# A change to a kernel

A Trainium2 kernel in Tile. Each change is traced through the code before it is run; then its result is given, and at the end why.

## The inputs

From the reference program:

~~~python
D_MODEL = 1024
BATCH = 1
SEQ = 512
DEPTH = 1
GRID_W = 64
CTX_LEN = 256
N_HEADS = 8
N_KV_HEADS = 2
HEAD_DIM = 128
ATTN_DIM = N_HEADS * HEAD_DIM
KV_DIM = N_KV_HEADS * HEAD_DIM
Q_BLOCK = 128
ROPE_THETA = 10000.0
ROPE_AXIS_DIM = HEAD_DIM // 2
SSM_DIM = 512
SSM_GROUP = 16
N_SSM_GROUPS = SSM_DIM // SSM_GROUP
SSM_STATE = 64
N_DIRECTIONS = 2
DT_MIN = 1e-3
DT_MAX = 1e-1
N_BRANCHES = 2
Q_END = ATTN_DIM
K_END = Q_END + KV_DIM
V_END = K_END + KV_DIM
U_END = V_END + SSM_DIM
D_IN = U_END + N_BRANCHES * D_MODEL
D_FF = 2816
CONV_W = 3
N_MOD = 6
EPS = 1e-6
kernel_name = 'hybrid_s5_gqa_convffn_dit_prefix'
~~~

The reference program's inputs, by name, type and shape:

~~~text
x: float32 [1, 512, 1024]
c: float32 [1, 1024]
ctx: float32 [1, 256, 1024]
c_ctx: float32 [1024]
w_mod: float32 [1, 1024, 6144]
b_mod: float32 [1, 6144]
norm1_w: float32 [1, 1024]
norm2_w: float32 [1, 1024]
w_in: float32 [1, 1024, 4096]
q_norm_w: float32 [1, 128]
k_norm_w: float32 [1, 128]
w_attn_br: float32 [1, 1024, 1024]
ssm_lambda_re: float32 [1, 2, 32, 64]
ssm_lambda_im: float32 [1, 2, 32, 64]
ssm_log_dt: float32 [1, 2, 32]
ssm_b_re: float32 [1, 2, 32, 64, 16]
ssm_b_im: float32 [1, 2, 32, 64, 16]
ssm_c_re: float32 [1, 2, 32, 16, 64]
ssm_c_im: float32 [1, 2, 32, 16, 64]
ssm_d: float32 [1, 512]
w_glu: float32 [1, 512, 2048]
w_out: float32 [1, 1024, 1024]
w_up: float32 [1, 1024, 5632]
conv_w: float32 [1, 3, 5632]
conv_b: float32 [1, 5632]
w_down: float32 [1, 2816, 1024]
final_norm_w: float32 [1024]
~~~

## The kernel

This version passes the check below.

~~~python
import math
from contextlib import ExitStack
import concourse.bass as bass
import concourse.tile as tile
from concourse import mybir
from concourse._compat import with_exitstack
F32 = mybir.dt.float32
F32R = mybir.dt.float32r
AF = mybir.ActivationFunctionType
OP = mybir.AluOpType
AX = mybir.AxisListType
D = 1024
KT = 8
L = 512
LC = 256
HEADS = 8
KVH = 2
HD = 128
REP = HEADS // KVH
NKEY = LC + L
NJ = 22
EPS = 1e-6
T2, K8, WR = 10, 13, 2
MAGIC = 12582912.0
TWO_PI = 2.0 * math.pi
TWO_PI_LO = 6.283185005187988
PI_LO = 3.1415925025939941
C1 = 6.28125
C2 = 0.0019350051879882812
C3 = TWO_PI - C1 - C2
PV_BMOD, PV_N1, PV_N2, PV_FN = 0, 48, 56, 64
PV_QK, PV_C, PV_CW, PV_CB = 72, 76, 92, 224
PV_N = 268
CS_ID, CS_KA, CS_KB = 0, 128, 128 + 104
CS_N = 128 + 104 + 128
SEC = 208
@with_exitstack
def hybrid_layer_kernel(ctx: ExitStack, tc: tile.TileContext, io, out):
    nc = tc.nc
    V, A, G, T, S = nc.vector, nc.scalar, nc.gpsimd, nc.tensor, nc.sync
    sb = ctx.enter_context(tc.tile_pool(name="sb", bufs=1))
    phase = ExitStack()
    scr = phase.enter_context(tc.tile_pool(name="ssm", bufs=1))
    def tz(shape, tag, bufs=1, dt=F32):
        return tl(shape, tag, bufs, dt, scr)
    pp = ctx.enter_context(tc.tile_pool(name="pp", bufs=1, space=bass.MemoryType.PSUM))
    def tl(shape, tag, bufs=1, dt=F32, pool=None):
        return (pool or sb).tile([128] + list(shape), dt, tag=tag, name=tag, bufs=bufs)
    def t2(n=512, dt=F32):
        return tl([n], "t2", T2, dt)
    def k8(shape, dt=F32):
        return tl(shape, "k8", K8, dt)
    def rows(n=512, dt=F32R, alloc=None):
        t = [(alloc or k8)([4, n], dt) for _ in range(2)]
        return [t[i // 4][:, i % 4] for i in range(8)]
    def bank(name="ps"):
        return pp.tile([128, 512], F32, tag="a", name=name, bufs=4)
    def bank2(name="ps2"):
        return pp.tile([128, 2, 512], F32, tag="s", name=name, bufs=2)
    def f(x):
        return x.bitcast(F32)
    def mm(ps, l, r, start, stop):
        return T.matmul(ps, l, r, start=start, stop=stop)
    def mm3(ps, l, r, start, stop):
        mm(ps, l[0], r[0], start, False)
        mm(ps, l[0], r[1], False, False)
        mm(ps, l[1], r[0], False, stop)
    def split(src, hi, lo):
        A.copy(hi, src)
        V.tensor_tensor(lo, src, f(hi), op=OP.subtract)
    def weight(src, shape, tags="w", raw=WR, bufs=2):
        r = tl(shape, tags + "r", raw)
        S.dma_start(r, src)
        h, l = tl(shape, tags + "h", bufs, F32R), tl(shape, tags + "l", bufs, F32R)
        split(r, h, l)
        return h, l
    def ap_of(base, dims, part=None):
        return bass.AP(tensor=base.tensor, offset=base.offset, ap=[base.ap[0]] + dims)
    pv = tl([PV_N], "pv")
    S.dma_start(pv, io["pv"])
    sp = tl([96], "sp")
    S.dma_start(sp, io["sp"])
    sd = sb.tile([32, 16], F32, tag="sd", name="sd")
    cst = tl([CS_N], "cst")
    S.dma_start(cst, io["cst"])
    S.dma_start(sd, io["sd"])
    ident = cst[:, CS_ID:CS_ID + 128]
    ones = tl([128], "ones")
    G.memset(ones, 1.0)
    cc = tl([8], "cc")
    for i, val in enumerate([EPS, EPS * HD, 0.5 * math.pi]):
        G.memset(cc[:, i:i + 1], val)
    eps, eps_hd, half_pi = cc[:, 0:1], cc[:, 1:2], cc[:, 2:3]
    x = [None] * 8
    for i in range(2):
        xt = k8([4, L])
        S.dma_start(xt, io["x"][:, 4 * i:4 * i + 4])
        x[4 * i:4 * i + 4] = [xt[:, j] for j in range(4)]
    cx = k8([KT, LC])
    S.dma_start(cx, io["ctx"])
    cs = tl([16], "cs")
    cin = pv[:, PV_C:PV_C + 16]
    A.activation(cs, cin, AF.Exp, scale=-1.0)
    V.tensor_scalar(cs, cs, 1.0, None, op0=OP.add)
    V.reciprocal(cs, cs)
    V.tensor_tensor(cs, cs, cin, op=OP.mult)
    def norm_stat(src, n, ps, first, last):
        sq = t2()
        A.activation(sq[:, :n], src, AF.Square)
        mm(ps, ones, sq[:, :n], first, last)
    def rstd_of(ps, n, dst, scale, b):
        A.activation(dst, ps, AF.Ln, scale=scale, bias=b)
        A.activation(dst, dst, AF.Exp, scale=-0.5)
    ps = bank()
    for k in range(KT):
        norm_stat(x[k], L, ps, k == 0, k == KT - 1)
    rs_x = t2()
    rstd_of(ps, L, rs_x, 1.0 / D, eps)
    ps = bank()
    for k in range(KT):
        norm_stat(cx[:, k], LC, ps[:, :LC], k == 0, k == KT - 1)
    rs_c = t2(256)
    rstd_of(ps[:, :LC], LC, rs_c, 1.0 / D, eps)
    sc1b = tl([8], "sc1b")
    V.tensor_scalar(sc1b, pv[:, PV_BMOD + 8:PV_BMOD + 16], 1.0, None, op0=OP.add)
    am = tl([KT, 2], "am")
    shm = tl([KT, 2], "shm")
    hh, hl = rows(), rows()
    ch, cl = k8([KT, LC], F32R), k8([KT, LC], F32R)
    ul = [bank2("ul") for _ in range(2)]
    uc = [bank("uc") for _ in range(2)]
    for k in range(KT):
        wm = k8([KT, 256])
        S.dma_start(wm, io["wmA"][k])
        wh, wl = weight(io["wu"][k], [512])
        ps = bank("mod")
        for v in range(2):
            for j in range(KT):
                mm(ps[:, 2 * v:2 * v + 2], wm[:, j, 128 * v:128 * v + 128], cs[:, 2 * j:2 * j + 2], j == 0, j == KT - 1)
        V.scalar_tensor_tensor(am[:, k], ps[:, 2:4], sc1b[:, k:k + 1],
                               pv[:, PV_N1 + k:PV_N1 + k + 1].to_broadcast([128, 2]), op0=OP.add, op1=OP.mult)
        V.tensor_scalar(shm[:, k], ps[:, 0:2], pv[:, PV_BMOD + k:PV_BMOD + k + 1], None, op0=OP.add)
        for src, rs, n, hi, lo, m in ((x[k], rs_x, L, hh[k], hl[k], 0), (cx[:, k], rs_c, LC, ch[:, k], cl[:, k], 1)):
            t = t2(n)
            V.scalar_tensor_tensor(t, src, am[:, k, m:m + 1], rs, op0=OP.mult, op1=OP.mult)
            A.activation(hi, t, AF.Identity, bias=shm[:, k, m:m + 1])
            V.scalar_tensor_tensor(lo, t, shm[:, k, m:m + 1], f(hi), op0=OP.add, op1=OP.subtract)
        for t in range(4):
            mm3(ul[t // 2][:, t % 2], (hh[k][:, t::4], hl[k][:, t::4]), (wh, wl), k == 0, k == KT - 1)
        for r in range(2):
            sl = slice(128 * r, 128 * r + 128)
            mm3(uc[r], (ch[:, k, sl], cl[:, k, sl]), (wh, wl), k == 0, k == KT - 1)
    u = tl([6, 16, 32], "k12")
    for r in range(2):
        for b in range(4):
            t, cb = 2 * r + b // 2, b % 2
            V.transpose(u[32 * t:32 * t + 32, cb].rearrange("p a b -> p (a b)"), uc[r][32 * b:32 * b + 32])
    for t in range(4):
        for b in range(4):
            V.transpose(u[32 * t:32 * t + 32, 2 + b].rearrange("p a b -> p (a b)"),
                        ul[t // 2][32 * b:32 * b + 32, t % 2])
    def sm(name, n=32):
        return tz([n], "z_" + name)
    def tt(o, a, b, op, eng=V):
        eng.tensor_tensor(o, a, b, op=op)
    lr, li, ld = sp[:, 0:32], sp[:, 32:64], sp[:, 64:96]
    dtt, ldt, mag, rho, ang = sm("dt"), sm("ldt"), sm("mag"), sm("rho"), sm("ang")
    A.activation(dtt, ld, AF.Exp)
    tt(ldt, lr, dtt, OP.mult)
    A.activation(mag, ldt, AF.Exp)
    A.activation(rho, ldt, AF.Exp, scale=4.0)
    tt(ang, li, dtt, OP.mult)
    def wrap(a, r, n):
        V.tensor_scalar(n, a, 1.0 / TWO_PI, MAGIC, op0=OP.mult, op1=OP.add)
        V.tensor_scalar(n, n, MAGIC, None, op0=OP.subtract)
        V.scalar_tensor_tensor(r, n, -C1, a, op0=OP.mult, op1=OP.add)
        V.scalar_tensor_tensor(r, n, -C2, r, op0=OP.mult, op1=OP.add)
        V.scalar_tensor_tensor(r, n, -C3, r, op0=OP.mult, op1=OP.add)
    z1, z2, ang4 = sm("n"), sm("n2"), sm("a4")
    r1, r4 = sm("r1"), sm("r4")
    wrap(ang, r1, z1)
    V.tensor_scalar(r1, r1, PI_LO, -PI_LO, op0=OP.min, op1=OP.max)
    V.tensor_scalar(ang4, ang, 4.0, None, op0=OP.mult)
    wrap(ang4, r4, z2)
    fr, fhi, flo = sm("fr"), sm("fhi"), sm("flo")
    V.tensor_scalar(fr, r4, 1.0 / TWO_PI, None, op0=OP.mult)
    V.tensor_scalar(fhi, fr, 192.0, None, op0=OP.add)
    V.tensor_scalar(fhi, fhi, 192.0, None, op0=OP.subtract)
    tt(flo, fr, fhi, OP.subtract)
    sn, co, ab = sm("sn"), sm("co"), sm("ab")
    A.activation(sn, r1, AF.Sin)
    A.activation(ab, r1, AF.Abs)
    A.activation(co, ab, AF.Sin, scale=-1.0, bias=half_pi)
    hs = tz([5, 2, 32], "hs")
    ws = tz([4, 2, 32], "ws")
    tt(hs[:, 1, 0], mag, co, OP.mult)
    tt(hs[:, 1, 1], mag, sn, OP.mult)
    c1, c2 = sm("c1"), sm("c2")
    def cmul(o, a, b):
        tt(c1, a[:, 0], b[:, 0], OP.mult)
        tt(c2, a[:, 1], b[:, 1], OP.mult)
        tt(o[:, 0], c1, c2, OP.subtract)
        tt(c1, a[:, 0], b[:, 1], OP.mult)
        tt(c2, a[:, 1], b[:, 0], OP.mult)
        tt(o[:, 1], c1, c2, OP.add)
    cmul(hs[:, 2], hs[:, 1], hs[:, 1])
    cmul(hs[:, 3], hs[:, 2], hs[:, 1])
    cmul(hs[:, 4], hs[:, 2], hs[:, 2])
    den, nr = sm("den"), sm("nr")
    tt(c1, lr, lr, OP.mult)
    tt(c2, li, li, OP.mult)
    tt(den, c1, c2, OP.add)
    V.reciprocal(den, den)
    V.tensor_scalar(nr, hs[:, 1, 0], 1.0, None, op0=OP.subtract)
    ni = hs[:, 1, 1]
    tt(c1, nr, lr, OP.mult)
    tt(c2, ni, li, OP.mult)
    tt(c1, c1, c2, OP.add)
    tt(ws[:, 0, 0], c1, den, OP.mult)
    tt(c1, ni, lr, OP.mult)
    tt(c2, nr, li, OP.mult)
    tt(c1, c1, c2, OP.subtract)
    tt(ws[:, 0, 1], c1, den, OP.mult)
    for e in range(1, 4):
        cmul(ws[:, e], ws[:, 0], hs[:, e])
    ka = cst[:, CS_KA:CS_KA + 104].rearrange("p (c a) -> p c a", c=8)
    kb = cst[:, CS_KB:CS_KB + 128].rearrange("p (c a) -> p c a", c=8)
    wa, wb = tz([32, 13], "wa"), tz([32, 16], "wb")
    for s in range(4):
        for kk, w, n in ((ka, wa, 13), (kb, wb, 16)):
            fh = fhi[:, 8 * s:8 * s + 8, None].to_broadcast([128, 8, n])
            fl = flo[:, 8 * s:8 * s + 8, None].to_broadcast([128, 8, n])
            o = w[:, 8 * s:8 * s + 8]
            ta, tq = tz([8, n], f"wt1_{n}"), tz([8, n], f"wt2_{n}")
            tt(ta, kk, fh, OP.mult, G)
            V.tensor_scalar(tq, ta, MAGIC, None, op0=OP.add)
            V.tensor_scalar(tq, tq, MAGIC, None, op0=OP.subtract)
            tt(ta, ta, tq, OP.subtract, G)
            tt(tq, kk, fl, OP.mult, G)
            tt(o, ta, tq, OP.add, G)
    wpad, hpad = k8([2, 2, 4, 128]), k8([2, 2, 4, 128])
    G.memset(wpad, 0.0)
    G.memset(hpad, 0.0)
    y = k8([4, 512])
    for s in range(4):
        cols = slice(8 * s, 8 * s + 8)
        bb, cb_, cp = tz([2, 8, 16], "bb"), tz([2, 8, 16], "cb"), tz([2, 8, 32], "cp")
        S.dma_start(bb, io["sb"][s])
        S.dma_start(cb_, io["sc"][s])
        S.dma_start(cp, io["scp"][s])
        def padded(src, scal, pad, slot):
            sre = scal[:, 0, cols]
            sim = scal[:, 1, cols]
            p1, p2 = tz([2, 8, 16], "pw1"), tz([2, 8, 16], "pw2")
            for p, sc_ in ((p1, sre), (p2, sim)):
                tt(p, src, sc_[:, None, :, None].to_broadcast([128, 2, 8, 16]), OP.mult, G)
            s0, s1 = slot
            for g in range(2):
                pa = slice(64 * g, 64 * g + 64)
                for ri in range(2):
                    b0 = pad[pa, ri, 0, 0, s0 * 32 + g * 16:]
                    o = ap_of(b0, [[512 + (s1 - s0) * 32, 2], [128, 4], [1, 16]])
                    a_, b_ = p1[pa, ri], p2[pa, 1 - ri]
                    tt(o, a_.rearrange("p (d k) q -> p d k q", d=2), b_.rearrange("p (d k) q -> p d k q", d=2),
                       OP.add if ri else OP.subtract)
        for e in range(4):
            padded(bb, ws[:, e], wpad, (3 - e, e))
        for e in range(1, 5):
            padded(cb_, hs[:, e], hpad, (e - 1, 4 - e))
        cn = tz([8, 32], "cn")
        V.tensor_scalar(cn, cp[:, 1], -1.0, None, op0=OP.mult)
        kps = bank("kps")
        for d in range(2):
            for k in range(4):
                o = kps[:, (d * 4 + k) * 32:(d * 4 + k) * 32 + 32]
                mm(o, wpad[:, 0, d, k], cp[:, 0, d * 4 + k], True, False)
                mm(o, wpad[:, 1, d, k], cn[:, d * 4 + k], False, True)
        kv_ = kps[:, 0:256].rearrange("p (d k q) -> p d k q", d=2, k=4)
        tp = t2().rearrange("p (k t q) -> p k t q", k=4, t=4)
        d0, d1 = (scr.tile([32, 4, 32], F32, tag=n, name=n) for n in ("d0", "d1"))
        tt(d0, cst[0:32, None, 0:32].to_broadcast([32, 4, 32]),
           sd[:, 4 * s:4 * s + 4, None].to_broadcast([32, 4, 32]), OP.mult, G)
        A.copy(d1, kv_[96:128, 0])
        tt(d0, d0, d1, OP.add)
        tt(d0, d0, kv_[0:32, 1], OP.add)
        for t in range(4):
            V.tensor_copy(tp[32 * t:32 * t + 32, :, t], d0)
        for tau in range(1, 4):
            for t in range(4 - tau):
                A.copy(tp[32 * t:32 * t + 32, :, t + tau], kv_[32 * (3 - tau):32 * (3 - tau) + 32, 0])
            for t in range(tau, 4):
                V.tensor_copy(tp[32 * t:32 * t + 32, :, t - tau], kv_[32 * tau:32 * tau + 32, 1])
        tph, tpl = (t2(dt=F32R).rearrange("p (k n) -> p k n", k=4) for _ in range(2))
        split(tp.rearrange("p k t q -> p k (t q)"), tph, tpl)
        yps = bank("yps")
        for k in range(4):
            pair = 4 * s + k
            cp2 = slice(8 * s + k, 8 * s + 8, 4)
            wv, wq = tz([2, 13, 16], "wv"), tz([2, SEC], "wq")
            tt(wv, wa[:, cp2, :, None].to_broadcast([128, 2, 13, 16]),
               wb[:, cp2, None, :].to_broadcast([128, 2, 13, 16]), OP.add, G)
            wv = wv.rearrange("p c a b -> p c (a b)")
            V.tensor_scalar(wq, wv, MAGIC, None, op0=OP.add)
            V.tensor_scalar(wq, wq, MAGIC, None, op0=OP.subtract)
            tt(wv, wv, wq, OP.subtract)
            A.activation(wq, wv, AF.Abs)
            tab = tz([2, 420], "t3", 4)
            tv = tab[:, :, 0:2 * SEC].rearrange("p c (d n) -> p c d n", d=2)
            A.activation(tv[:, 0], wq, AF.Sin, scale=-TWO_PI_LO, bias=half_pi)
            A.activation(tv[:, 1], wv, AF.Sin, scale=TWO_PI_LO)
            tout = tab.rearrange("p c (d n) -> p c d n", d=2)
            gps = bank("gps")
            for d in range(2):
                for ri in range(2):
                    i = 2 * d + ri
                    T.transpose(gps[:, 128 * i:128 * i + 128], wpad[:, ri, d, k], ident)
            gst = k8([4, 4, 128], F32R)
            gh, gl = gst[:, 0], gst[:, 1]
            split(gps.rearrange("p (i n) -> p i n", i=4), gh, gl)
            h_h, h_l = (gst[:, 2 + i].rearrange("p (r d) n -> p r d n", r=2) for i in range(2))
            split(hpad[:, :, :, k], h_h, h_l)
            uh, ulo = tz([192], "uh", 2, F32R), tz([192], "ulo", 2, F32R)
            split(u[:, :, pair], uh.rearrange("p (c i) -> p c i", c=6), ulo.rearrange("p (c i) -> p c i", c=6))
            gp = bank2("gp")
            for d in range(2):
                for ri in range(2):
                    i = 2 * d + ri
                    mm3(gp[:, d, 192 * ri:192 * ri + 192], (gh[:, i], gl[:, i]), (uh, ulo), True, True)
            gv = gp[:, :, 0:384].rearrange("p d (r n) -> p d r n", r=2)
            p1, p2 = tz([2, 2, 192], "t3", 4), tz([2, 2, 192], "t3", 4)
            cosb = tv[:, 0, :, None, 0:192].to_broadcast([128, 2, 2, 192])
            sinb = tv[:, 1, :, None, 0:192].to_broadcast([128, 2, 2, 192])
            tt(p1, gv, cosb, OP.mult)
            tt(p2, gv, sinb, OP.mult)
            tt(p1[:, :, 0], p1[:, :, 0], p2[:, :, 1], OP.add, G)
            tt(p1[:, :, 1], p2[:, :, 0], p1[:, :, 1], OP.subtract, G)
            st = tz([2, 2, 256], "st")
            for ri in range(2):
                c0 = 8 * s + k
                V.tensor_tensor_scan(st[:, 0, ri, 0:192], rho[:, c0:c0 + 1].to_broadcast([128, 192]), p1[:, 0, ri], 0.0,
                                     op0=OP.mult, op1=OP.add)
                c0 += 4
                V.tensor_tensor_scan(st[:, 1, ri, 253:189:-1], rho[:, c0:c0 + 1].to_broadcast([128, 64]),
                                     p1[:, 1, ri, 63::-1], 0.0, op0=OP.mult, op1=OP.add)
                V.tensor_tensor_scan(st[:, 1, ri, 189:61:-1], rho[:, c0:c0 + 1].to_broadcast([128, 128]),
                                     p1[:, 1, ri, 191:63:-1], st[:, 1, ri, 190:191], op0=OP.mult, op1=OP.add)
            q1, q2 = (t2().rearrange("p (d r n) -> p d r n", d=2, r=2) for _ in range(2))
            sv = st[:, :, :, 63:191]
            tt(q1, sv, tout[:, 0, :, None, 63:191].to_broadcast([128, 2, 2, 128]), OP.mult, G)
            tt(q2, sv, tout[:, 1, :, None, 63:191].to_broadcast([128, 2, 2, 128]), OP.mult, G)
            tt(q1[:, :, 0], q1[:, :, 0], q2[:, :, 1], OP.add, G)
            tt(q1[:, :, 1], q1[:, :, 1], q2[:, :, 0], OP.subtract, G)
            zh, zl = (t2(dt=F32R).rearrange("p (d r n) -> p d r n", d=2, r=2) for _ in range(2))
            split(q1, zh, zl)
            o = yps[:, 128 * k:128 * k + 128]
            mm3(o, (tph[:, k], tpl[:, k]), (uh[:, 64:192], ulo[:, 64:192]), True, False)
            for d in range(2):
                for ri in range(2):
                    mm3(o, (h_h[:, ri, d], h_l[:, ri, d]), (zh[:, d, ri], zl[:, d, ri]), False, d + ri == 2)
        for t in range(4):
            A.copy(y[32 * s:32 * s + 32, :, t::4], yps[32 * t:32 * t + 32].rearrange("p (k c) -> p k c", k=4))
    def proj(src, i):
        w = weight(src[i], [KT, 128])
        ps = bank("proj")
        for k in range(KT):
            mm3(ps, (w[0][:, k], w[1][:, k]), (hh[k], hl[k]), k == 0, k == KT - 1)
        return ps
    ms = rows(dt=F32)
    for i in range(8):
        A.activation(ms[i], proj(io["wgs"], i), AF.Tanh, scale=0.5)
    phase.close()
    phase = ExitStack()
    scr = phase.enter_context(tc.tile_pool(name="attn", bufs=1))
    rc, rsn = t2(), t2()
    S.dma_start(rc, io["rope"][0])
    S.dma_start(rsn, io["rope"][1])
    qct, qst = tz([512], "qct"), tz([512], "qst")
    kct, kst = t2(), t2()
    for i, t_, r_ in ((0, qct, rc), (1, qst, rsn), (2, kct, rc), (3, kst, rsn)):
        V.tensor_scalar(t_, r_, pv[:, PV_QK + i:PV_QK + i + 1], None, op0=OP.mult)
    def rope(ps, ct, st_, o):
        t1 = t2()
        V.tensor_tensor(o, ps, ct, op=OP.mult)
        V.tensor_tensor(t1[0:64], ps[64:128], st_[0:64], op=OP.mult)
        V.tensor_tensor(t1[64:128], ps[0:64], st_[64:128], op=OP.mult)
        G.tensor_tensor(o, o, t1, op=OP.add)
    kk = tl([2, KVH, NKEY], "k12", 1, F32R)
    kh, kl = kk[:, 0], kk[:, 1]
    for g in range(KVH):
        w = weight(io["wk"][g], [KT, 128])
        for n, off in ((LC, 0), (L, LC)):
            ps = bank("kp")[:, :n]
            for k in range(KT):
                mm3(ps, (w[0][:, k], w[1][:, k]), (hh[k], hl[k]) if off else (ch[:, k], cl[:, k]), k == 0, k == KT - 1)
            ss = bank("kss")[:, :n]
            norm_stat(ps, n, ss, True, True)
            rs = t2(n)
            rstd_of(ss, n, rs, 1.0 / HD, eps)
            kr = t2(n)
            if off:
                rope(ps, kct, kst, kr)
                G.tensor_tensor(kr, kr, rs, op=OP.mult)
            else:
                V.scalar_tensor_tensor(kr, ps, pv[:, PV_QK + 2:PV_QK + 3], rs, op0=OP.mult, op1=OP.mult)
            split(kr, kh[:, g, off:off + n], kl[:, g, off:off + n])
    wv_ = [weight(io["wv"][i], [4, 256]) for i in range(2)]
    vh, vl = k8([6, 256], F32R), k8([6, 256], F32R)
    for j in range(6):
        ps = bank("vp")[:, :256]
        for k in range(KT):
            if j < 2:
                st_ = (ch[:, k, 128 * j:128 * j + 128], cl[:, k, 128 * j:128 * j + 128])
            else:
                st_ = (hh[k][:, 128 * j - 256:128 * j - 128], hl[k][:, 128 * j - 256:128 * j - 128])
            w = wv_[k // 4]
            mm3(ps, st_, (w[0][:, k % 4], w[1][:, k % 4]), k == 0, k == KT - 1)
        split(ps, vh[:, j], vl[:, j])
    yh, yl = k8([4, 512], F32R), k8([4, 512], F32R)
    A.activation(y, y, AF.Gelu_apprx_tanh)
    split(y, yh, yl)
    for i in range(8):
        w = weight(io["wglu"][i], [4, 256])
        pa, pb = bank("ga"), bank("gb")
        for p, o in ((pa, 0), (pb, 128)):
            for k in range(4):
                mm3(p, (w[0][:, k, o:o + 128], w[1][:, k, o:o + 128]), (yh[:, k], yl[:, k]), k == 0, k == 3)
        tb = t2()
        A.activation(tb, pb, AF.Tanh, scale=0.5)
        V.scalar_tensor_tensor(tb, tb, 1.0, pa, op0=OP.add, op1=OP.mult)
        V.scalar_tensor_tensor(ms[i], ms[i], 1.0, tb, op0=OP.add, op1=OP.mult)
    ah, al = [], []
    for h in range(HEADS):
        g = h // REP
        if h % 4 == 0:
            for o in (ah, al):
                t = k8([4, 512], F32R)
                o += [t[:, i] for i in range(4)]
        ps = proj(io["wq"], h)
        sq = t2()
        A.activation(sq, ps, AF.Square)
        qr = t2()
        rope(ps, qct, qst, qr)
        qh, ql = tz([512], "qh", 2, F32R), tz([512], "ql", 2, F32R)
        split(qr, qh, ql)
        ssp = bank("qss")
        for b in range(4):
            mm(ssp[:, b:b + 1], sq[:, 128 * b:128 * b + 128], ones[:, 0:1], True, True)
        rq = tz([4], "rq", 2)
        rstd_of(ssp[:, 0:4], 4, rq, 1.0, eps_hd)
        P = [tz([NKEY], "P", 4) for _ in range(4)]
        sm_, nb = tz([4], "sum", 2), tz([4], "nb", 2)
        for b in range(4):
            sc_ = bank2("sc")
            qs = (qh[:, 128 * b:128 * b + 128], ql[:, 128 * b:128 * b + 128])
            mm3(sc_[:, 0], qs, (kh[:, g, 0:512], kl[:, g, 0:512]), True, True)
            mm3(sc_[:, 1, 0:256], qs, (kh[:, g, 512:768], kl[:, g, 512:768]), True, True)
            sv = sc_.rearrange("p a b -> p (a b)")[:, 0:NKEY]
            V.tensor_reduce(nb[:, b:b + 1], sv, axis=AX.X, op=OP.max)
            V.scalar_tensor_tensor(nb[:, b:b + 1], nb[:, b:b + 1], -1.0, rq[:, b:b + 1], op0=OP.mult, op1=OP.mult)
            A.activation(P[b], sv, AF.Exp, scale=rq[:, b:b + 1], bias=nb[:, b:b + 1], accum_out=sm_[:, b:b + 1])
            V.reciprocal(sm_[:, b:b + 1], sm_[:, b:b + 1])
            V.tensor_scalar(P[b], P[b], sm_[:, b:b + 1], None, op0=OP.mult)
        po = bank("po")
        for j in range(6):
            tps = bank("tps")
            for b in range(4):
                T.transpose(tps[:, 128 * b:128 * b + 128], P[b][:, 128 * j:128 * j + 128], ident)
            pth, ptl = tz([512], "pth", 3, F32R), tz([512], "ptl", 3, F32R)
            split(tps, pth, ptl)
            vs = slice(128 * g, 128 * g + 128)
            mm3(po, (vh[:, j, vs], vl[:, j, vs]), (pth, ptl), j == 0, j == 5)
        split(po, ah[h], al[h])
    phase.close()
    scr = ctx.enter_context(tc.tile_pool(name="tail", bufs=1))
    mods = tl([4, KT], "mods")
    for v in range(4):
        acc = tz([1024], "acc")
        for k in range(KT):
            wm = tl([1024], "wr", WR)
            S.dma_start(wm, io["wmB"][v, k])
            if k == 0:
                V.tensor_scalar(acc, wm, cs[:, 0:1], None, op0=OP.mult)
            else:
                V.scalar_tensor_tensor(acc, wm, cs[:, 2 * k:2 * k + 1], acc, op0=OP.mult, op1=OP.add)
        ps = bank("mod2")
        for i in range(KT):
            mm(ps[:, i:i + 1], acc[:, 128 * i:128 * i + 128], ones[:, 0:1], True, True)
        V.tensor_tensor(mods[:, v], ps[:, 0:KT], pv[:, PV_BMOD + 16 + 8 * v:PV_BMOD + 24 + 8 * v], op=OP.add)
    g1, sh2, sc2, g2 = (mods[:, v] for v in range(4))
    g1q, a2 = tl([KT], "g1q"), tl([KT], "a2")
    V.tensor_scalar(g1q, g1, 0.25, None, op0=OP.mult)
    V.scalar_tensor_tensor(a2, sc2, 1.0, pv[:, PV_N2:PV_N2 + 8], op0=OP.add, op1=OP.mult)
    t8 = lambda shape, dt: tz(shape, "t8", 4, dt)
    mh, ml = rows(alloc=t8), rows(alloc=t8)
    for i in range(8):
        ps = proj(io["wga"], i)
        tg = t2()
        A.activation(tg, ps, AF.Tanh, scale=0.5)
        w = weight(io["wab"][i], [KT, 128])
        ps = bank("pab")
        for k in range(KT):
            mm3(ps, (w[0][:, k], w[1][:, k]), (ah[k], al[k]), k == 0, k == KT - 1)
        V.scalar_tensor_tensor(tg, tg, 1.0, ps, op0=OP.add, op1=OP.mult)
        V.scalar_tensor_tensor(tg, tg, 2.0, ms[i], op0=OP.mult, op1=OP.add)
        split(tg, mh[i], ml[i])
    x1 = []
    for i in range(2):
        xt = k8([4, L])
        S.dma_start(xt, io["x"][:, 4 * i:4 * i + 4])
        x1 += [xt[:, j] for j in range(4)]
    sps = bank("n2")
    for i in range(8):
        w = weight(io["wo"][i], [KT, 128])
        ps = bank("po2")
        for k in range(KT):
            mm3(ps, (w[0][:, k], w[1][:, k]), (mh[k], ml[k]), k == 0, k == KT - 1)
        V.scalar_tensor_tensor(x1[i], ps, g1q[:, i:i + 1], x1[i], op0=OP.mult, op1=OP.add)
        norm_stat(x1[i], L, sps, i == 0, i == 7)
    rs2 = t2()
    rstd_of(sps, L, rs2, 1.0 / D, eps)
    fh, fl = rows(), rows()
    for k in range(KT):
        t = t2()
        V.scalar_tensor_tensor(t, x1[k], a2[:, k:k + 1], rs2, op0=OP.mult, op1=OP.mult)
        A.activation(fh[k], t, AF.Identity, bias=sh2[:, k:k + 1])
        V.scalar_tensor_tensor(fl[k], t, sh2[:, k:k + 1], f(fh[k]), op0=OP.add, op1=OP.subtract)
    acth, actl = [], []
    for n in range(5):
        for o in (acth, actl):
            t = k8([4, 512], F32R) if n < 3 else t8([4, 512], F32R)
            o += [t[:, i] for i in range(4)]
    t = tl([4, 512], "k12", 1, F32R)
    acth += [t[:, 0], t[:, 1]]
    actl += [t[:, 2], t[:, 3]]
    for j in range(NJ):
        zs = []
        for half in range(2):
            w = weight(io["wup"][j, half], [KT, 128])
            ps = bank("up")
            for k in range(KT):
                mm3(ps, (w[0][:, k], w[1][:, k]), (fh[k], fl[k]), k == 0, k == KT - 1)
            i = half * NJ + j
            cw = [pv[:, PV_CW + 44 * t + i:PV_CW + 44 * t + i + 1] for t in range(3)]
            z = t2()
            A.activation(z, ps, AF.Identity, scale=cw[1], bias=pv[:, PV_CB + i:PV_CB + i + 1])
            V.scalar_tensor_tensor(z[:, 1:512], ps[:, 0:511], cw[0], z[:, 1:512], op0=OP.mult, op1=OP.add)
            V.scalar_tensor_tensor(z[:, 0:511], ps[:, 1:512], cw[2], z[:, 0:511], op0=OP.mult, op1=OP.add)
            zs.append(z)
        sg = t2()
        A.activation(sg, zs[1], AF.Silu)
        G.tensor_tensor(sg, sg, zs[0], op=OP.mult)
        split(sg, acth[j], actl[j])
    fps = bank("fn")
    for i in range(8):
        ps = bank("down")
        for q in range(3):
            n = (8, 8, 6)[q]
            w = weight(io["wdn"][i][:, 8 * q:8 * q + n], [n, 128])
            for k in range(n):
                j = 8 * q + k
                mm3(ps, (w[0][:, k], w[1][:, k]), (acth[j], actl[j]), j == 0, j == NJ - 1)
        V.scalar_tensor_tensor(x1[i], ps, g2[:, i:i + 1], x1[i], op0=OP.mult, op1=OP.add)
        norm_stat(x1[i], L, fps, i == 0, i == 7)
    rsf = t2()
    rstd_of(fps, L, rsf, 1.0 / D, eps)
    for i in range(8):
        o = t2()
        V.scalar_tensor_tensor(o, x1[i], pv[:, PV_FN + i:PV_FN + i + 1], rsf, op0=OP.mult, op1=OP.mult)
        S.dma_start(out[:, i], o)
def _layout(i):
    import numpy as np
    def cols(a):
        return a.reshape(-1, 128).T
    a = {k: np.asarray(v) for k, v in i.items()}
    dt = a["x"].dtype
    io = {}
    io["x"] = a["x"][0].T.reshape(8, 128, L).transpose(1, 0, 2)
    io["ctx"] = a["ctx"][0].reshape(64, 4, D).transpose(2, 1, 0).reshape(8, 128, LC).transpose(1, 0, 2)
    perm = np.concatenate([np.arange(0, HD, 2), np.arange(1, HD, 2)])
    swap = np.roll(perm, 64)
    qn, kn = a["q_norm_w"][0], a["k_norm_w"][0]
    cond = np.stack([cols(a["c"][0]), cols(a["c_ctx"])], 2).reshape(128, 16)
    io["pv"] = np.concatenate([
        cols(a["b_mod"][0]), cols(a["norm1_w"][0]), cols(a["norm2_w"][0]), cols(a["final_norm_w"]),
        np.stack([qn[perm], qn[swap], kn[perm], kn[swap]], 1), cond,
        np.concatenate([cols(a["conv_w"][0, t]) for t in range(3)], 1), cols(a["conv_b"][0])], 1)
    def pairs(v):
        v = v.reshape(2, 4, 4, 2, 64, *v.shape[3:])
        r = tuple(range(5, v.ndim))
        return v.transpose(3, 4, 1, 0, 2, *r).reshape(128, 32, *v.shape[5:])
    full = lambda v: np.broadcast_to(v[:, :, None], (2, 32, 64))
    io["sp"] = np.concatenate([pairs(a["ssm_lambda_re"][0]), pairs(a["ssm_lambda_im"][0]),
                               pairs(full(a["ssm_log_dt"][0]))], 1)
    bl = lambda re, im: np.stack([re, im], 1).reshape(128, 2, 4, 8, -1).transpose(2, 0, 1, 3, 4)
    io["sb"] = bl(pairs(a["ssm_b_re"][0]), pairs(a["ssm_b_im"][0]))
    cre, cim = (pairs(a[n][0].transpose(0, 1, 3, 2)) for n in ("ssm_c_re", "ssm_c_im"))
    io["sc"] = bl(cre, cim)
    def pad(v):
        o = np.zeros((128, 32, 2, 16), dt)
        o[:64, :, 0], o[64:, :, 1] = v[:64], v[64:]
        return o.reshape(128, 32, 32)
    io["scp"] = bl(pad(cre), pad(cim))
    io["sd"] = a["ssm_d"][0].reshape(16, 32).T
    fwd_a, bwd_a = list(range(13)), [3, 2, 1, 0, 11, 10, 9, 8, 7, 6, 5, 4, 3]
    ka = np.array([fwd_a] * 4 + [bwd_a] * 4, dt) * 16
    kb = np.array([list(range(16))] * 4 + [list(range(15, -1, -1))] * 4, dt)
    io["cst"] = np.concatenate([np.eye(128, dtype=dt), np.broadcast_to(ka.reshape(1, -1), (128, 104)),
                                np.broadcast_to(kb.reshape(1, -1), (128, 128))], 1)
    rows, colp = np.divmod(np.arange(L), 64)
    inv = (np.float32(10000.0) ** (-np.arange(0, 64, 2, dtype=np.float32) / np.float32(64))).astype(np.float32)
    an = np.concatenate([rows.astype(np.float32)[None] * inv[:, None], colp.astype(np.float32)[None] * inv[:, None]], 0)
    c_, s_ = np.cos(an), np.sin(an)
    io["rope"] = np.stack([np.concatenate([c_, c_], 0), np.concatenate([-s_, s_], 0)]).astype(dt)
    wm = a["w_mod"][0].reshape(8, 128, 6, 8, 128)
    io["wmA"] = wm[:, :, 0:2].transpose(3, 1, 0, 2, 4).reshape(8, 128, 8, 256)
    io["wmB"] = wm[:, :, 2:].reshape(8, 128, 4, 1024).transpose(2, 0, 1, 3)
    w = a["w_in"][0]
    q, k, v, u, gs = w[:, :1024], w[:, 1024:1280], w[:, 1280:1536], w[:, 1536:2048], w[:, 2048:]
    def tiles(m, n=128):
        return m.reshape(m.shape[0] // 128, 128, m.shape[1] // n, n).transpose(2, 1, 0, 3)
    io["wq"] = tiles(q.reshape(D, HEADS, HD)[:, :, perm].reshape(D, -1))
    io["wk"] = tiles(k.reshape(D, KVH, HD)[:, :, perm].reshape(D, -1))
    io["wv"] = v.reshape(2, 4, 128, 256).transpose(0, 2, 1, 3)
    io["wu"] = u.reshape(8, 128, 512)
    io["wga"], io["wgs"] = tiles(gs[:, :D]), tiles(gs[:, D:])
    io["wab"], io["wo"] = tiles(a["w_attn_br"][0]), tiles(a["w_out"][0])
    wg = a["w_glu"][0].reshape(4, 4, 32, 2, 8, 128)
    io["wglu"] = wg.transpose(4, 0, 2, 1, 3, 5).reshape(8, 128, 4, 256)
    io["wup"] = tiles(a["w_up"][0]).reshape(2, NJ, 128, 8, 128).transpose(1, 0, 2, 3, 4)
    io["wdn"] = tiles(a["w_down"][0])
    return {k: np.ascontiguousarray(v) for k, v in io.items()}
def kernel(**inputs):
    import numpy as np
    import concourse.bacc as _bacc
    from concourse.bass_utils import run_bass_kernel_spmd as _run
    arrays = _layout(inputs)
    nc = _bacc.Bacc("TRN2", target_bir_lowering=False, num_devices=1)
    io = {n: nc.dram_tensor(n, v.shape, mybir.dt.from_np(v.dtype), kind="ExternalInput").ap() for n, v in arrays.items()}
    out = nc.dram_tensor("out", (128, KT, L), F32, kind="ExternalOutput").ap()
    with tile.TileContext(nc, schedule_with_timeline_sim=True) as tc:
        hybrid_layer_kernel(tc, io, out)
    r = _run(nc, [arrays], core_ids=[0])
    got = np.asarray(r.results[0]["out"])
    return np.ascontiguousarray(got.transpose(1, 0, 2).reshape(D, L).T)[None]
~~~

## The check

Each version is built for the chip and then run in the instruction-level simulator with its race detector on. The run must end, and the outputs must be finite and agree with the reference within bounds. A version can fail by a data race, a semaphore race, a deadlock, NaN or inf, wrong values, a read of memory that it has not written, or a refusal by the build. The simulator fills memory that was never written with NaN and refuses most reads of bytes that still belong to an earlier tile. Tile gives a tile its slot at its first write; tiles of one tag take their slots in the order in which the code first writes them, while other ready work may be reordered; a deadlock over slots is found when the kernel is built.

## Change 1, to the kernel above

~~~diff
--- before.py
+++ after.py
@@ -20,7 +20,7 @@
 NKEY = LC + L
 NJ = 22
 EPS = 1e-6
-T2, K8, WR = 10, 13, 2
+T2, WR = 10, 2
 MAGIC = 12582912.0
 TWO_PI = 2.0 * math.pi
 TWO_PI_LO = 6.283185005187988
@@ -48,19 +48,34 @@
         return (pool or sb).tile([128] + list(shape), dt, tag=tag, name=tag, bufs=bufs)
     def t2(n=512, dt=F32):
         return tl([n], "t2", T2, dt)
-    def k8(shape, dt=F32):
-        return tl(shape, "k8", K8, dt)
-    def rows(n=512, dt=F32R, alloc=None):
-        t = [(alloc or k8)([4, n], dt) for _ in range(2)]
+    SLOTS = {"x8": 2, "h8": 4, "c8": 2, "y8": 1, "w8": 2, "g8": 2}
+    def k8(tag, shape, dt=F32):
+        return tl(shape, tag, SLOTS[tag], dt)
+    def rows(tag, dt=F32R, alloc=k8):
+        t = [alloc(tag, [4, 512], dt) for _ in range(2)]
         return [t[i // 4][:, i % 4] for i in range(8)]
-    def bank(name="ps"):
-        return pp.tile([128, 512], F32, tag="a", name=name, bufs=4)
+    def bank(name="ps", tag="a"):
+        return pp.tile([128, 512], F32, tag=tag, name=name, bufs=2)
+    acts = {"load": None, "run": []}
+    def nosync(ins, prev):
+        tc.add_manual_dep(ins, prev.name, mybir.DependencyInfo(mybir.DependencyClass.NoSync, mybir.DependencyReason.DATA),
+                          reason="order")
+    def table(name):
+        i = A.preload_act_table_set(name).ins
+        for p in acts["run"]:
+            nosync(i, p)
+        acts["load"], acts["run"] = i, [i]
+    def act(*a, **k):
+        i = A.activation(*a, **k).ins
+        nosync(i, acts["load"])
+        acts["run"].append(i)
     def bank2(name="ps2"):
         return pp.tile([128, 2, 512], F32, tag="s", name=name, bufs=2)
     def f(x):
         return x.bitcast(F32)
+    T_last = [None]
     def mm(ps, l, r, start, stop):
-        return T.matmul(ps, l, r, start=start, stop=stop)
+        T_last[0] = T.matmul(ps, l, r, start=start, stop=stop).ins
     def mm3(ps, l, r, start, stop):
         mm(ps, l[0], r[0], start, False)
         mm(ps, l[0], r[1], False, False)
@@ -93,14 +108,15 @@
     eps, eps_hd, half_pi = cc[:, 0:1], cc[:, 1:2], cc[:, 2:3]
     x = [None] * 8
     for i in range(2):
-        xt = k8([4, L])
+        xt = k8("x8", [4, L])
         S.dma_start(xt, io["x"][:, 4 * i:4 * i + 4])
         x[4 * i:4 * i + 4] = [xt[:, j] for j in range(4)]
-    cx = k8([KT, LC])
+    cx = k8("y8", [KT, LC])
     S.dma_start(cx, io["ctx"])
+    table("natural_log_exp_and_others")
     cs = tl([16], "cs")
     cin = pv[:, PV_C:PV_C + 16]
-    A.activation(cs, cin, AF.Exp, scale=-1.0)
+    act(cs, cin, AF.Exp, scale=-1.0)
     V.tensor_scalar(cs, cs, 1.0, None, op0=OP.add)
     V.reciprocal(cs, cs)
     V.tensor_tensor(cs, cs, cin, op=OP.mult)
@@ -109,8 +125,8 @@
         A.activation(sq[:, :n], src, AF.Square)
         mm(ps, ones, sq[:, :n], first, last)
     def rstd_of(ps, n, dst, scale, b):
-        A.activation(dst, ps, AF.Ln, scale=scale, bias=b)
-        A.activation(dst, dst, AF.Exp, scale=-0.5)
+        act(dst, ps, AF.Ln, scale=scale, bias=b)
+        act(dst, dst, AF.Exp, scale=-0.5)
     ps = bank()
     for k in range(KT):
         norm_stat(x[k], L, ps, k == 0, k == KT - 1)
@@ -125,12 +141,12 @@
     V.tensor_scalar(sc1b, pv[:, PV_BMOD + 8:PV_BMOD + 16], 1.0, None, op0=OP.add)
     am = tl([KT, 2], "am")
     shm = tl([KT, 2], "shm")
-    hh, hl = rows(), rows()
-    ch, cl = k8([KT, LC], F32R), k8([KT, LC], F32R)
+    hh, hl = rows("h8"), rows("h8")
+    ch, cl = k8("c8", [KT, LC], F32R), k8("c8", [KT, LC], F32R)
     ul = [bank2("ul") for _ in range(2)]
-    uc = [bank("uc") for _ in range(2)]
+    uc = [bank("uc", "b") for _ in range(2)]
     for k in range(KT):
-        wm = k8([KT, 256])
+        wm = k8("g8", [KT, 256])
         S.dma_start(wm, io["wmA"][k])
         wh, wl = weight(io["wu"][k], [512])
         ps = bank("mod")
@@ -150,6 +166,7 @@
         for r in range(2):
             sl = slice(128 * r, 128 * r + 128)
             mm3(uc[r], (ch[:, k, sl], cl[:, k, sl]), (wh, wl), k == 0, k == KT - 1)
+    ulast = T_last[0]
     u = tl([6, 16, 32], "k12")
     for r in range(2):
         for b in range(4):
@@ -165,10 +182,10 @@
         eng.tensor_tensor(o, a, b, op=op)
     lr, li, ld = sp[:, 0:32], sp[:, 32:64], sp[:, 64:96]
     dtt, ldt, mag, rho, ang = sm("dt"), sm("ldt"), sm("mag"), sm("rho"), sm("ang")
-    A.activation(dtt, ld, AF.Exp)
+    act(dtt, ld, AF.Exp)
     tt(ldt, lr, dtt, OP.mult)
-    A.activation(mag, ldt, AF.Exp)
-    A.activation(rho, ldt, AF.Exp, scale=4.0)
+    act(mag, ldt, AF.Exp)
+    act(rho, ldt, AF.Exp, scale=4.0)
     tt(ang, li, dtt, OP.mult)
     def wrap(a, r, n):
         V.tensor_scalar(n, a, 1.0 / TWO_PI, MAGIC, op0=OP.mult, op1=OP.add)
@@ -187,10 +204,11 @@
     V.tensor_scalar(fhi, fr, 192.0, None, op0=OP.add)
     V.tensor_scalar(fhi, fhi, 192.0, None, op0=OP.subtract)
     tt(flo, fr, fhi, OP.subtract)
+    table("silu_and_others")
     sn, co, ab = sm("sn"), sm("co"), sm("ab")
-    A.activation(sn, r1, AF.Sin)
+    act(sn, r1, AF.Sin)
     A.activation(ab, r1, AF.Abs)
-    A.activation(co, ab, AF.Sin, scale=-1.0, bias=half_pi)
+    act(co, ab, AF.Sin, scale=-1.0, bias=half_pi)
     hs = tz([5, 2, 32], "hs")
     ws = tz([4, 2, 32], "ws")
     tt(hs[:, 1, 0], mag, co, OP.mult)
@@ -238,10 +256,10 @@
             tt(ta, ta, tq, OP.subtract, G)
             tt(tq, kk, fl, OP.mult, G)
             tt(o, ta, tq, OP.add, G)
-    wpad, hpad = k8([2, 2, 4, 128]), k8([2, 2, 4, 128])
+    wpad, hpad = k8("w8", [2, 2, 4, 128]), k8("w8", [2, 2, 4, 128])
     G.memset(wpad, 0.0)
     G.memset(hpad, 0.0)
-    y = k8([4, 512])
+    y = k8("y8", [4, 512])
     for s in range(4):
         cols = slice(8 * s, 8 * s + 8)
         bb, cb_, cp = tz([2, 8, 16], "bb"), tz([2, 8, 16], "cb"), tz([2, 8, 32], "cp")
@@ -269,7 +287,7 @@
             padded(cb_, hs[:, e], hpad, (e - 1, 4 - e))
         cn = tz([8, 32], "cn")
         V.tensor_scalar(cn, cp[:, 1], -1.0, None, op0=OP.mult)
-        kps = bank("kps")
+        kps = bank("kps", "b")
         for d in range(2):
             for k in range(4):
                 o = kps[:, (d * 4 + k) * 32:(d * 4 + k) * 32 + 32]
@@ -292,7 +310,7 @@
                 V.tensor_copy(tp[32 * t:32 * t + 32, :, t - tau], kv_[32 * tau:32 * tau + 32, 1])
         tph, tpl = (t2(dt=F32R).rearrange("p (k n) -> p k n", k=4) for _ in range(2))
         split(tp.rearrange("p k t q -> p k (t q)"), tph, tpl)
-        yps = bank("yps")
+        yps = bank("yps", "b")
         for k in range(4):
             pair = 4 * s + k
             cp2 = slice(8 * s + k, 8 * s + 8, 4)
@@ -306,15 +324,15 @@
             A.activation(wq, wv, AF.Abs)
             tab = tz([2, 420], "t3", 4)
             tv = tab[:, :, 0:2 * SEC].rearrange("p c (d n) -> p c d n", d=2)
-            A.activation(tv[:, 0], wq, AF.Sin, scale=-TWO_PI_LO, bias=half_pi)
-            A.activation(tv[:, 1], wv, AF.Sin, scale=TWO_PI_LO)
+            act(tv[:, 0], wq, AF.Sin, scale=-TWO_PI_LO, bias=half_pi)
+            act(tv[:, 1], wv, AF.Sin, scale=TWO_PI_LO)
             tout = tab.rearrange("p c (d n) -> p c d n", d=2)
-            gps = bank("gps")
+            gps = bank("gps", "b")
             for d in range(2):
                 for ri in range(2):
                     i = 2 * d + ri
-                    T.transpose(gps[:, 128 * i:128 * i + 128], wpad[:, ri, d, k], ident)
-            gst = k8([4, 4, 128], F32R)
+                    nosync(T.transpose(gps[:, 128 * i:128 * i + 128], wpad[:, ri, d, k], ident).ins, ulast)
+            gst = k8("g8", [4, 4, 128], F32R)
             gh, gl = gst[:, 0], gst[:, 1]
             split(gps.rearrange("p (i n) -> p i n", i=4), gh, gl)
             h_h, h_l = (gst[:, 2 + i].rearrange("p (r d) n -> p r d n", r=2) for i in range(2))
@@ -365,9 +383,23 @@
         for k in range(KT):
             mm3(ps, (w[0][:, k], w[1][:, k]), (hh[k], hl[k]), k == 0, k == KT - 1)
         return ps
-    ms = rows(dt=F32)
+    ms = rows("x8", F32)
     for i in range(8):
-        A.activation(ms[i], proj(io["wgs"], i), AF.Tanh, scale=0.5)
+        act(ms[i], proj(io["wgs"], i), AF.Tanh, scale=0.5)
+    yh, yl = k8("c8", [4, 512], F32R), k8("c8", [4, 512], F32R)
+    table("gelu_apprx_tanh_and_others")
+    act(y, y, AF.Gelu_apprx_tanh)
+    split(y, yh, yl)
+    for i in range(8):
+        w = weight(io["wglu"][i], [4, 256])
+        pa, pb = bank("ga"), bank("gb")
+        for p, o in ((pa, 0), (pb, 128)):
+            for k in range(4):
+                mm3(p, (w[0][:, k, o:o + 128], w[1][:, k, o:o + 128]), (yh[:, k], yl[:, k]), k == 0, k == 3)
+        tb = t2()
+        act(tb, pb, AF.Tanh, scale=0.5)
+        V.scalar_tensor_tensor(tb, tb, 1.0, pa, op0=OP.add, op1=OP.mult)
+        V.scalar_tensor_tensor(ms[i], ms[i], 1.0, tb, op0=OP.add, op1=OP.mult)
     phase.close()
     phase = ExitStack()
     scr = phase.enter_context(tc.tile_pool(name="attn", bufs=1))
@@ -385,6 +417,7 @@
         V.tensor_tensor(t1[64:128], ps[0:64], st_[64:128], op=OP.mult)
         G.tensor_tensor(o, o, t1, op=OP.add)
     kk = tl([2, KVH, NKEY], "k12", 1, F32R)
+    table("natural_log_exp_and_others")
     kh, kl = kk[:, 0], kk[:, 1]
     for g in range(KVH):
         w = weight(io["wk"][g], [KT, 128])
@@ -392,7 +425,7 @@
             ps = bank("kp")[:, :n]
             for k in range(KT):
                 mm3(ps, (w[0][:, k], w[1][:, k]), (hh[k], hl[k]) if off else (ch[:, k], cl[:, k]), k == 0, k == KT - 1)
-            ss = bank("kss")[:, :n]
+            ss = bank("kss", "b")[:, :n]
             norm_stat(ps, n, ss, True, True)
             rs = t2(n)
             rstd_of(ss, n, rs, 1.0 / HD, eps)
@@ -404,7 +437,7 @@
                 V.scalar_tensor_tensor(kr, ps, pv[:, PV_QK + 2:PV_QK + 3], rs, op0=OP.mult, op1=OP.mult)
             split(kr, kh[:, g, off:off + n], kl[:, g, off:off + n])
     wv_ = [weight(io["wv"][i], [4, 256]) for i in range(2)]
-    vh, vl = k8([6, 256], F32R), k8([6, 256], F32R)
+    vh, vl = k8("w8", [6, 256], F32R), k8("w8", [6, 256], F32R)
     for j in range(6):
         ps = bank("vp")[:, :256]
         for k in range(KT):
@@ -415,25 +448,12 @@
             w = wv_[k // 4]
             mm3(ps, st_, (w[0][:, k % 4], w[1][:, k % 4]), k == 0, k == KT - 1)
         split(ps, vh[:, j], vl[:, j])
-    yh, yl = k8([4, 512], F32R), k8([4, 512], F32R)
-    A.activation(y, y, AF.Gelu_apprx_tanh)
-    split(y, yh, yl)
-    for i in range(8):
-        w = weight(io["wglu"][i], [4, 256])
-        pa, pb = bank("ga"), bank("gb")
-        for p, o in ((pa, 0), (pb, 128)):
-            for k in range(4):
-                mm3(p, (w[0][:, k, o:o + 128], w[1][:, k, o:o + 128]), (yh[:, k], yl[:, k]), k == 0, k == 3)
-        tb = t2()
-        A.activation(tb, pb, AF.Tanh, scale=0.5)
-        V.scalar_tensor_tensor(tb, tb, 1.0, pa, op0=OP.add, op1=OP.mult)
-        V.scalar_tensor_tensor(ms[i], ms[i], 1.0, tb, op0=OP.add, op1=OP.mult)
     ah, al = [], []
     for h in range(HEADS):
         g = h // REP
         if h % 4 == 0:
             for o in (ah, al):
-                t = k8([4, 512], F32R)
+                t = k8("g8" if h < 4 else "c8", [4, 512], F32R)
                 o += [t[:, i] for i in range(4)]
         ps = proj(io["wq"], h)
         sq = t2()
@@ -442,7 +462,7 @@
         rope(ps, qct, qst, qr)
         qh, ql = tz([512], "qh", 2, F32R), tz([512], "ql", 2, F32R)
         split(qr, qh, ql)
-        ssp = bank("qss")
+        ssp = bank("qss", "b")
         for b in range(4):
             mm(ssp[:, b:b + 1], sq[:, 128 * b:128 * b + 128], ones[:, 0:1], True, True)
         rq = tz([4], "rq", 2)
@@ -457,10 +477,10 @@
             sv = sc_.rearrange("p a b -> p (a b)")[:, 0:NKEY]
             V.tensor_reduce(nb[:, b:b + 1], sv, axis=AX.X, op=OP.max)
             V.scalar_tensor_tensor(nb[:, b:b + 1], nb[:, b:b + 1], -1.0, rq[:, b:b + 1], op0=OP.mult, op1=OP.mult)
-            A.activation(P[b], sv, AF.Exp, scale=rq[:, b:b + 1], bias=nb[:, b:b + 1], accum_out=sm_[:, b:b + 1])
+            act(P[b], sv, AF.Exp, scale=rq[:, b:b + 1], bias=nb[:, b:b + 1], accum_out=sm_[:, b:b + 1])
             V.reciprocal(sm_[:, b:b + 1], sm_[:, b:b + 1])
             V.tensor_scalar(P[b], P[b], sm_[:, b:b + 1], None, op0=OP.mult)
-        po = bank("po")
+        po = bank("po", "b")
         for j in range(6):
             tps = bank("tps")
             for b in range(4):
@@ -490,12 +510,13 @@
     g1q, a2 = tl([KT], "g1q"), tl([KT], "a2")
     V.tensor_scalar(g1q, g1, 0.25, None, op0=OP.mult)
     V.scalar_tensor_tensor(a2, sc2, 1.0, pv[:, PV_N2:PV_N2 + 8], op0=OP.add, op1=OP.mult)
-    t8 = lambda shape, dt: tz(shape, "t8", 4, dt)
-    mh, ml = rows(alloc=t8), rows(alloc=t8)
+    t8 = lambda tag, shape, dt: tz(shape, tag, 4, dt)
+    mh, ml = rows("t8", alloc=t8), rows("t8", alloc=t8)
+    table("silu_and_others")
     for i in range(8):
         ps = proj(io["wga"], i)
         tg = t2()
-        A.activation(tg, ps, AF.Tanh, scale=0.5)
+        act(tg, ps, AF.Tanh, scale=0.5)
         w = weight(io["wab"][i], [KT, 128])
         ps = bank("pab")
         for k in range(KT):
@@ -505,10 +526,10 @@
         split(tg, mh[i], ml[i])
     x1 = []
     for i in range(2):
-        xt = k8([4, L])
+        xt = k8("x8", [4, L])
         S.dma_start(xt, io["x"][:, 4 * i:4 * i + 4])
         x1 += [xt[:, j] for j in range(4)]
-    sps = bank("n2")
+    sps = bank("n2", "b")
     for i in range(8):
         w = weight(io["wo"][i], [KT, 128])
         ps = bank("po2")
@@ -517,17 +538,19 @@
         V.scalar_tensor_tensor(x1[i], ps, g1q[:, i:i + 1], x1[i], op0=OP.mult, op1=OP.add)
         norm_stat(x1[i], L, sps, i == 0, i == 7)
     rs2 = t2()
+    table("natural_log_exp_and_others")
     rstd_of(sps, L, rs2, 1.0 / D, eps)
-    fh, fl = rows(), rows()
+    fh, fl = rows("h8"), rows("h8")
     for k in range(KT):
         t = t2()
         V.scalar_tensor_tensor(t, x1[k], a2[:, k:k + 1], rs2, op0=OP.mult, op1=OP.mult)
         A.activation(fh[k], t, AF.Identity, bias=sh2[:, k:k + 1])
         V.scalar_tensor_tensor(fl[k], t, sh2[:, k:k + 1], f(fh[k]), op0=OP.add, op1=OP.subtract)
+    table("silu_and_others")
     acth, actl = [], []
     for n in range(5):
         for o in (acth, actl):
-            t = k8([4, 512], F32R) if n < 3 else t8([4, 512], F32R)
+            t = k8(("g8", "c8", "w8")[n], [4, 512], F32R) if n < 3 else t8("t8", [4, 512], F32R)
             o += [t[:, i] for i in range(4)]
     t = tl([4, 512], "k12", 1, F32R)
     acth += [t[:, 0], t[:, 1]]
@@ -547,10 +570,10 @@
             V.scalar_tensor_tensor(z[:, 0:511], ps[:, 1:512], cw[2], z[:, 0:511], op0=OP.mult, op1=OP.add)
             zs.append(z)
         sg = t2()
-        A.activation(sg, zs[1], AF.Silu)
+        act(sg, zs[1], AF.Silu)
         G.tensor_tensor(sg, sg, zs[0], op=OP.mult)
         split(sg, acth[j], actl[j])
-    fps = bank("fn")
+    fps = bank("fn", "b")
     for i in range(8):
         ps = bank("down")
         for q in range(3):
@@ -562,6 +585,7 @@
         V.scalar_tensor_tensor(x1[i], ps, g2[:, i:i + 1], x1[i], op0=OP.mult, op1=OP.add)
         norm_stat(x1[i], L, fps, i == 0, i == 7)
     rsf = t2()
+    table("natural_log_exp_and_others")
     rstd_of(fps, L, rsf, 1.0 / D, eps)
     for i in range(8):
         o = t2()
~~~

### Trace

1. The diff, hunk by hunk.
- `K8` goes. `SLOTS` splits the old 13-slot tag into `x8` 2, `h8` 4, `c8` 2, `y8` 1, `w8` 2, `g8` 2.
- `bank` gets a tag, `a` or `b`, with 2 buffers each.
- `nosync`, `table` and `act` order activations around table loads. `mm` records `T_last`.
- `x` takes `x8`, `cx` takes `y8`, `hh`/`hl` take `h8`, `ch`/`cl` take `c8`, `wm` takes `g8`.
- `uc`, `kps`, `yps`, `gps`, `kss`, `qss`, `po`, `n2` and `fn` take bank tag `b`. `ulast` is recorded, and the `gps` transposes are ordered after it.
- `wpad`/`hpad` and `vh`/`vl` take `w8`, `y` takes `y8`, `gst` takes `g8`, `ms` and `x1` take `x8`.
- `yh`/`yl` take `c8`, and the GELU and GLU block moves from after the V projection to before `phase.close()`.
- `ah`/`al` take `g8` for heads 0-3 and `c8` for heads 4-7. `fh`/`fl` take `h8`. `acth`/`actl` take `g8`, `c8`, `w8`, then `t8`.
- Table loads are added before each group of activations.

2. SBUF and PSUM space. The slots sum to 2+4+2+1+2+2 = 13, and the largest tile of each tag is 8 KiB: `[4,512]`, `[8,256]` and `[2,2,4,128]` are each 2048 fp32. `vh` `[6,256]` is 6 KiB and fits. Growth is nil. PSUM: `a` 2 banks, `b` 2 banks, `s` 2 tiles of 2 banks, which makes 8. The Trainium skill's PSUM page gives 8 banks per partition. It fits.

3. Helper names. `table("natural_log_exp_and_others")` stands before the first `act`, so `acts["load"]` is set when `nosync(i, acts["load"])` runs. `rows(tag, dt, alloc=k8)` binds `k8` defined above it, and `t8` takes `tag, shape, dt` in the same order. `rows("x8", F32)` passes the dtype in its place. The body of `preload_act_table_set` is not shown, so nothing rests on it.

4. Bank tag `b` in the scan part. Two `uc` banks are held over the eight trips of `k`, then released by the `V.transpose` reads. For s = 0, `kps` and `yps` take the two slots. `gps` for k = 0 waits for `kps`, whose readers (`A.copy(d1, ...)` and the `tp` copies) do not need `gps`. For k = 1 `gps` waits for the split of the previous one. For s = 3 the pattern repeats after `yps` is copied into `y`. Can `gps` be stuck behind `yps`? No: `gps` never needs `yps` freed within an `s`.

5. Bank tag `a` in the same stretch. The two statistics banks and then `mod` rotate over two slots. Each is read by `rstd_of` or by the `am`/`shm` lines without needing the next. The later GLU pair `pa`, `pb` fills both slots, and both readers need only those two. It closes.

6. Tags `x8`, `y8`, `h8`. `x` is last read in the modulation loop, before `ms`; `ms` is last read in the gate loop, before the `x1` loads. `cx` is last read at k = 7, and `y` is first written after it. `hh`/`hl` are last read by `proj(io["wga"], 7)`, before `fh`/`fl`. All earlier tenants finish before the next ones in code order, and nothing their release needs lies behind the new tile.

7. Tags `g8`, `w8`. `wm` runs 8 trips, then `gst` 16 trips, each released inside its own trip or the next. Then `ah`/`al` for heads 0-3 stay until the `wab` products, and `acth`/`actl` of n = 0 follow them. `wpad`/`hpad` end with s = 3, k = 3; then come `vh`/`vl`, and later n = 2 of `acth`. These close too.

8. Tag `c8`, two slots. First tenants: `ch, cl = k8("c8", [KT, LC], F32R), k8("c8", ...)`. Next in the new order: `yh, yl = k8("c8", [4, 512], F32R), ...`, first written by `split(y, yh, yl)`, now before `phase.close()`. Are `ch` and `cl` finished by then? They are read in `uc`, but also in the K loop, `(hh[k], hl[k]) if off else (ch[:, k], cl[:, k])`, at g = 0 and g = 1 with off = 0, and in the V loop for j = 0 and 1, `st_ = (ch[:, k, 128 * j:...], cl[...])`. Both loops now come after the split. So `yh` needs `ch` released, and that release waits for the V matmuls of j = 1.

9. Could the scheduler run the K and V matmuls ahead of the split? The K loop needs `weight(io["wk"][g], [KT, 128])`, with tags `wr`, `wh`, `wl` at 2 buffers. Tiles of one tag are first written in code order, so the eight `wglu` tiles come before `wk[0]`. `wglu[0]` and `wglu[1]` take the two `wh` slots. `wglu[2]` needs the slot of `wglu[0]`, released by the GLU matmuls of i = 0, which read `yh[:, k]` and `yl[:, k]`. Those have no data until `yh` has a slot.

10. The cycle, closed: `yh` waits for `ch` to be released; `ch` waits for the K and V matmuls; those wait for `wk` and `wv` weights; these wait for `wglu[2]` and later ones; these wait for the GLU matmuls, which wait for `yh`. A second loop agrees: `kp` is in bank tag `a` behind `ga` and `gb` for i = 0, which cannot be finished without `yh`. A third is the `natural_log_exp_and_others` load ahead of the K norm, tied by `nosync` to the GLU Tanh activations.

11. Does another slot free `yh`? `c8` has exactly two, both held by `ch` and `cl`. The single 13-slot tag is gone, so nothing spare can be lent. The wait has no exit on any order.

12. Forecast. Spaces, banks and the other tags close. The `c8` wait of step 10 holds on every schedule, and a deadlock over slots shows when the kernel is built, before any value or race can be seen. The expected result is a deadlock, with `yh` waiting for the slot of `ch`.

Verdict before the run: it deadlocks (chance of passing: 3 in 100).

### Result

The version deadlocked.

~~~text
DeadlockException: Deadlock detected!
Tile x8_5516 (needed by I-5517, InstDMACopy from kernel.py::530) is waiting for a slot of tag 'x8' (without tag= or offset=, a tile's tag is its name) of pool 'sb' (bufs=2); all of that tag's slots are held by x8_2462, x8_2463.
Tile wh_2800 (needed by I-2802, InstTensorCopy from kernel.py::84) is waiting for a slot of tag 'wh' (without tag= or offset=, a tile's tag is its name) of pool 'sb' (bufs=2); all of that tag's slots are held by wh_2728, wh_2764.
Tile wr_2870 (needed by I-2871, InstDMACopy from kernel.py::88) is waiting for a slot of tag 'wr' (without tag= or offset=, a tile's tag is its name) of pool 'sb' (bufs=2); all of that tag's slots are held by wr_2798, wr_2834.
Tile c8_2720 (needed by I-2724, InstTensorCopy from kernel.py::84) is waiting for a slot of tag 'c8' (without tag= or offset=, a tile's tag is its name) of pool 'sb' (bufs=2); all of that tag's slots are held by c8_154, c8_155.
If the tiles on a line above must be live at the same time, raise bufs= for their tag or give some of them another tag.
  line 664, in kernel: with tile.TileContext(nc, schedule_with_timeline_sim=True) as tc:
~~~

## Trying a fix

Steps 8 to 11 found it. The message's `c8_2720` is `yh`, needed by I-2724, the `A.copy` in `split`; `c8_154` and `c8_155` are `ch` and `cl`. The lines for `wh_2800`, `wr_2870` and `x8_5516` queue behind. `yh`/`yl` need a tag free at that point: `g8`.

~~~diff
--- before.py
+++ after.py
@@ -387,5 +387,5 @@
     for i in range(8):
         act(ms[i], proj(io["wgs"], i), AF.Tanh, scale=0.5)
-    yh, yl = k8("c8", [4, 512], F32R), k8("c8", [4, 512], F32R)
+    yh, yl = k8("g8", [4, 512], F32R), k8("g8", [4, 512], F32R)
     table("gelu_apprx_tanh_and_others")
     act(y, y, AF.Gelu_apprx_tanh)
~~~

Tag `g8` then serves `wm`, `gst`, `yh`/`yl`, `ah`/`al` of heads 0-3 and `acth`/`actl` of n = 0, never more than two live in code order. `ch`/`cl` keep `c8` through the V loop, before heads 4-7. Sizes stay 8 KiB and the sum 13 slots. Banks `a` and `b` also need at most two each. The remaining risk is the unprinted behaviour of the table preloads and their ordering, which the deadlock may have hidden. Chance of passing: 90 in 100.

The patched version passed the check.

The run confirms that moving `yh`/`yl` to `g8` removes the wait, and that the unprinted table preloads hide no second fault under this check; the patched version was not run on a chip. It cures the fault and keeps the block's early place. It adds waits for slots: `yh`/`yl` wait for the last `gst` tiles, and `ah`/`al` of heads 0-3 for the GLU matmuls. `w8`, free between `wpad`/`hpad` and `vh`/`vl`, is another place, untested.

## Why change 1 failed

A tile gets its slot at its first write, and tiles of one tag are first written in code order; both rules are stated with the check. So where a tag is full, the last readers of the holder whose slot is needed must be able to run without the new tile. They can when they and all that they need come ahead of it in code order. A later reader can run ahead too, but only if nothing that it needs waits for the new tile.

Before the change the GELU and GLU block stood after the V loop, behind every reader of `ch` and `cl`, and one `k8` tag of 13 slots served all these tiles.

On a chip. The build stops while the instructions are being ordered, so no program exists and nothing reaches a chip.

The trace in hindsight. The cause was reached: steps 8 to 11 decided it, and the message and the patched version bear them out.

Step 4 is false: "`kps` and `yps` take the two slots. `gps` for k = 0 waits for `kps`". `yps` is first written by `mm3(o, (tph[:, k], ...))`, after the `gps` transposes of k = 0, so for s = 0 `kps` and that `gps` come first, and `yps` reuses a slot afterwards. Its conclusion, no stall in tag `b`, is not contradicted.

Step 3 left the body of `preload_act_table_set` unseen; nothing rested on it. The second and third loops of step 10 are not named by the message. The result settles the doubt of step 9, whether the K and V matmuls could run ahead: they did not.

To carry over. When one shared slot tag is split into small ones and a block is moved earlier, list for each tile of a full tag the last reader of its current holders, and check that this reader can run before the new tile's first write. A reader that comes later in code order can still do so, unless something that it needs, such as a slot queued in another tag, waits for the new tile.
